# A change to a kernel

A Trainium2 kernel in Tile. Each change is traced through the code before it is run; then its result is given, and at the end why.

## The reference

~~~python
import jax
import jax.numpy as jnp
from jax import lax
import numpy as np
D_MODEL = 1024
BATCH = 1
SEQ = 1024
DEPTH = 1
DEC_BATCH = 1
DEC_SEQ = 64
PAST_LEN = 512
CHUNK = 64
LEFT_CHUNKS = 8
BAND = 512
N_HEADS_SB = 8
N_HEADS_CB = 8
HEAD_DIM = 64
WIDTH_SB = 512
WIDTH_CB = 512
REL_CLIP = 128
Q_BLOCK = 128
EPS = 1e-6
NEG_INF = -1e30
ATTN_SCALE = 0.125
IN_COLS = 6144
SPLIT_POINTS = (512, 1024, 1536, 2048, 2560, 3072, 3584, 4096, 5120)
kernel_name = "hybrid_stickbreak_chunkband_stream_step"
def rms_norm(x, w):
    xf = x.astype(jnp.float32)
    ms = jnp.mean(xf * xf, axis=-1, keepdims=True)
    return (xf * lax.rsqrt(ms + EPS)).astype(x.dtype) * w
def project(x, norm_w, w_in, q_norm_w, k_norm_w):
    h = rms_norm(x, norm_w) @ w_in
    sb_q, sb_k, sb_v, sb_z, cb_q, cb_k, cb_v, cb_z, g_sb, g_cb = jnp.split(h, SPLIT_POINTS, axis=-1)
    lead = x.shape[:-1]
    sb_q = sb_q.reshape(lead + (N_HEADS_SB, HEAD_DIM))
    sb_k = sb_k.reshape(lead + (N_HEADS_SB, HEAD_DIM))
    sb_v = sb_v.reshape(lead + (N_HEADS_SB, HEAD_DIM))
    cb_q = rms_norm(cb_q.reshape(lead + (N_HEADS_CB, HEAD_DIM)), q_norm_w)
    cb_k = rms_norm(cb_k.reshape(lead + (N_HEADS_CB, HEAD_DIM)), k_norm_w)
    cb_v = cb_v.reshape(lead + (N_HEADS_CB, HEAD_DIM))
    return sb_q, sb_k, sb_v, sb_z, cb_q, cb_k, cb_v, cb_z, g_sb, g_cb
def stick_breaking(q, k, v, q_pos, k_pos):
    z = jnp.einsum("bqhd,bkhd->bhqk", q, k).astype(jnp.float32) * ATTN_SCALE
    causal = k_pos[None, :] < q_pos[:, None]
    log_beta = jax.nn.log_sigmoid(z)
    log_keep = jnp.where(causal, jax.nn.log_sigmoid(-z), 0.0)
    suffix = lax.cumsum(log_keep, axis=3, reverse=True) - log_keep
    w = jnp.where(causal, jnp.exp(log_beta + suffix), 0.0)
    return jnp.einsum("bhqk,bkhd->bqhd", w.astype(v.dtype), v)
def band_attention(q, k, v, q_pos, k_pos, rel_bias):
    s = jnp.einsum("...qhd,...khd->...hqk", q, k).astype(jnp.float32) * ATTN_SCALE
    rel = jnp.clip(q_pos[..., :, None] - k_pos[..., None, :], -REL_CLIP, REL_CLIP) + REL_CLIP
    bias = jnp.moveaxis(rel_bias[:, rel], 0, -3).astype(jnp.float32)
    mask = (k_pos >= 0)[..., None, None, :]
    s = jnp.where(mask, s + bias, NEG_INF)
    p = jax.nn.softmax(s, axis=-1).astype(v.dtype)
    return jnp.einsum("...hqk,...khd->...qhd", p, v)
def chunk_band(kv, nc):
    b = kv.shape[0]
    kc = kv.reshape((b, nc, CHUNK) + kv.shape[2:])
    kp = jnp.pad(kc, ((0, 0), (LEFT_CHUNKS, 0), (0, 0), (0, 0), (0, 0)))
    return jnp.concatenate([kp[:, o:o + nc] for o in range(LEFT_CHUNKS + 1)], axis=2)
def merge(x, o_sb, z_sb, o_cb, z_cb, g_sb, g_cb, w_proj_sb, w_proj_cb, w_out):
    lead = x.shape[:-1]
    b_sb = (o_sb.reshape(lead + (WIDTH_SB,)) * jax.nn.silu(z_sb)) @ w_proj_sb
    b_cb = (o_cb.reshape(lead + (WIDTH_CB,)) * jax.nn.silu(z_cb)) @ w_proj_cb
    h = jax.nn.sigmoid(g_sb) * b_sb + jax.nn.sigmoid(g_cb) * b_cb
    return x + h @ w_out
def setup_inputs(seed: int = 0) -> dict:
    key = jax.random.key(seed)
    ks = jax.random.split(key, 14)
    f = jnp.float32
    r = min(BAND, PAST_LEN)
    def nrm(k, shape, scale):
        return jax.random.normal(k, shape, f) * scale
    return {
        "x_prompt": nrm(ks[0], (BATCH, SEQ, D_MODEL), 1.0),
        "x_sample": nrm(ks[1], (DEC_BATCH, DEC_SEQ, D_MODEL), 1.0),
        "cache_sb_k": nrm(ks[2], (DEPTH, DEC_BATCH, PAST_LEN, N_HEADS_SB, HEAD_DIM), 1.0),
        "cache_sb_v": nrm(ks[3], (DEPTH, DEC_BATCH, PAST_LEN, N_HEADS_SB, HEAD_DIM), 1.0),
        "cache_cb_k": nrm(ks[4], (DEPTH, DEC_BATCH, r, N_HEADS_CB, HEAD_DIM), 1.0),
        "cache_cb_v": nrm(ks[5], (DEPTH, DEC_BATCH, r, N_HEADS_CB, HEAD_DIM), 1.0),
        "norm_w": 1.0 + nrm(ks[6], (DEPTH, D_MODEL), 0.05),
        "w_in": nrm(ks[7], (DEPTH, D_MODEL, IN_COLS), D_MODEL ** -0.5),
        "q_norm_w": 1.0 + nrm(ks[8], (DEPTH, HEAD_DIM), 0.05),
        "k_norm_w": 1.0 + nrm(ks[9], (DEPTH, HEAD_DIM), 0.05),
        "rel_bias": nrm(ks[10], (DEPTH, N_HEADS_CB, 2 * REL_CLIP + 1), 0.5),
        "w_proj_sb": nrm(ks[11], (DEPTH, WIDTH_SB, D_MODEL), WIDTH_SB ** -0.5),
        "w_proj_cb": nrm(ks[12], (DEPTH, WIDTH_CB, D_MODEL), WIDTH_CB ** -0.5),
        "w_out": nrm(ks[13], (DEPTH, D_MODEL, D_MODEL), D_MODEL ** -0.5),
    }
def reference(x_prompt, x_sample, cache_sb_k, cache_sb_v, cache_cb_k, cache_cb_v,
              norm_w, w_in, q_norm_w, k_norm_w, rel_bias, w_proj_sb, w_proj_cb, w_out):
    b, t, _ = x_prompt.shape
    tn = x_sample.shape[1]
    p = cache_sb_k.shape[2]
    r = cache_cb_k.shape[2]
    nc = t // CHUNK
    nb = t // Q_BLOCK
    keep = min(BAND, t)
    pos_p = jnp.arange(t)
    qpos_blocks = pos_p.reshape(nb, Q_BLOCK)
    cb_qpos = pos_p.reshape(nc, CHUNK)
    cb_kpos = (jnp.arange(nc)[:, None] - LEFT_CHUNKS) * CHUNK + jnp.arange((LEFT_CHUNKS + 1) * CHUNK)[None, :]
    sb_s_kpos = jnp.arange(p + tn)
    s_qpos = p + jnp.arange(tn)
    cb_s_kpos = p - r + jnp.arange(r + tn)
    y_p, y_s = x_prompt, x_sample
    sb_k_p, sb_v_p, cb_k_p, cb_v_p = [], [], [], []
    sb_k_s, sb_v_s, cb_k_s, cb_v_s = [], [], [], []
    for l in range(DEPTH):
        sq, sk, sv, sz, cq, ck, cv, cz, gs, gc = project(y_p, norm_w[l], w_in[l], q_norm_w[l], k_norm_w[l])
        qb = jnp.moveaxis(sq.reshape(b, nb, Q_BLOCK, N_HEADS_SB, HEAD_DIM), 1, 0)
        o_sb = lax.map(lambda a: stick_breaking(a[0], sk, sv, a[1], pos_p), (qb, qpos_blocks))
        o_sb = jnp.moveaxis(o_sb, 0, 1).reshape(b, t, N_HEADS_SB, HEAD_DIM)
        o_cb = band_attention(cq.reshape(b, nc, CHUNK, N_HEADS_CB, HEAD_DIM),
                              chunk_band(ck, nc), chunk_band(cv, nc),
                              cb_qpos, cb_kpos, rel_bias[l])
        o_cb = o_cb.reshape(b, t, N_HEADS_CB, HEAD_DIM)
        y_p_next = merge(y_p, o_sb, sz, o_cb, cz, gs, gc, w_proj_sb[l], w_proj_cb[l], w_out[l])
        sb_k_p.append(sk)
        sb_v_p.append(sv)
        cb_k_p.append(ck[:, t - keep:])
        cb_v_p.append(cv[:, t - keep:])
        sq2, sk2, sv2, sz2, cq2, ck2, cv2, cz2, gs2, gc2 = project(y_s, norm_w[l], w_in[l], q_norm_w[l], k_norm_w[l])
        k_all = jnp.concatenate([cache_sb_k[l].astype(sk2.dtype), sk2], axis=1)
        v_all = jnp.concatenate([cache_sb_v[l].astype(sv2.dtype), sv2], axis=1)
        o_sb2 = stick_breaking(sq2, k_all, v_all, s_qpos, sb_s_kpos)
        kb = jnp.concatenate([cache_cb_k[l].astype(ck2.dtype), ck2], axis=1)
        vb = jnp.concatenate([cache_cb_v[l].astype(cv2.dtype), cv2], axis=1)
        o_cb2 = band_attention(cq2, kb, vb, s_qpos, cb_s_kpos, rel_bias[l])
        y_s_next = merge(y_s, o_sb2, sz2, o_cb2, cz2, gs2, gc2, w_proj_sb[l], w_proj_cb[l], w_out[l])
        sb_k_s.append(sk2)
        sb_v_s.append(sv2)
        cb_k_s.append(ck2)
        cb_v_s.append(cv2)
        y_p, y_s = y_p_next, y_s_next
    return (y_p, y_s,
            jnp.stack(sb_k_p), jnp.stack(sb_v_p), jnp.stack(cb_k_p), jnp.stack(cb_v_p),
            jnp.stack(sb_k_s), jnp.stack(sb_v_s), jnp.stack(cb_k_s), jnp.stack(cb_v_s))
_drawn_inputs = setup_inputs
def setup_inputs(seed=0):
    import zlib
    import numpy as np
    out = dict(_drawn_inputs(seed))
    spreads = {}
    factors = {'cache_sb_k': 4.589, 'cache_cb_k': 3.275, 'q_norm_w': 8.0, 'rel_bias': 4.11}
    for name, (base, spread) in spreads.items():
        noise = np.random.default_rng([zlib.crc32(name.encode()), seed]).standard_normal(out[name].shape)
        drawn = base * np.exp(spread * noise) if base else spread * noise
        out[name] = jnp.asarray(drawn.astype(out[name].dtype))
    for name, factor in factors.items():
        out[name] = (out[name] * factor).astype(out[name].dtype)
    return out
~~~

## The kernel

This version passes the check below. Parts that the changes do not touch are left out, as marked.

~~~python
from contextlib import ExitStack
import concourse.bass as bass
import concourse.tile as tile
from concourse import mybir
from concourse._compat import with_exitstack
from concourse.masks import make_identity
F32 = mybir.dt.float32
F32R = mybir.dt.float32r
AF = mybir.ActivationFunctionType
OP = mybir.AluOpType
AX = mybir.AxisListType
PS = bass.MemoryType.PSUM
DR = bass.MemoryType.DRAM
D = 1024
KT = 8
NP = 1024
NS = 64
T = NP + NS
NT = 9
PAST = 512
# ... lines 21 to 24 left out
HF = T // 2
XC = [(0, 256), (256, HF)]
XO = 576
@with_exitstack
def hybrid_step_kernel(ctx: ExitStack, tc: tile.TileContext, x_prompt, x_sample, c_sbk, c_sbv, c_cbk, c_cbv,
# ... lines 30 to 32 left out
    V, A, G, TE, SP = nc.vector, nc.scalar, nc.gpsimd, nc.tensor, nc.sync
# ... lines 34 to 36 left out
    w_in, w_out, w_proj_sb, w_proj_cb = w_in[0], w_out[0], w_proj_sb[0], w_proj_cb[0]
    c_sbk, c_sbv, c_cbk, c_cbv = (a[0, 0].rearrange("t h d -> t (h d)") for a in (c_sbk, c_sbv, c_cbk, c_cbv))
    o_sbk_p, o_sbv_p, o_cbk_p, o_cbv_p, o_sbk_s, o_sbv_s, o_cbk_s, o_cbv_s = (
# ... lines 40 to 47 left out
    def tok(prompt, sample, t):
        return prompt[t * 128:(t + 1) * 128] if t < 8 else sample[:, :]
# ... lines 50 to 53 left out
        for c0, c1, n0 in ((0, 512, 0), (512, XO, NP), (XO, T, 512)):
# ... lines 55 to 58 left out
    dram = ctx.enter_context(tc.tile_pool(name="dram", bufs=1, space=DR))
    d_sbv = dram.tile([T, 512], F32, name="d_sbv")
    d_dv = dram.tile([T + PAST, 512], F32, name="d_dv")
    d_cbv = dram.tile([T, 512], F32, name="d_cbv")
# ... lines 63 to 71 left out
    def pad(pool, n):
        pool.tile([128, n // 4], F32, name=f"pad{n}", bufs=1)
# ... lines 74 to 77 left out
    wpool = ctx.enter_context(tc.tile_pool(name="wp", bufs=2))
    turn = [0]
    def shifted(pool, shape, odd):
        o = 0 if turn[0] % 2 == odd else 32
        turn[0] += 1
        t = pool.tile([128, 1056], F32R, name="wlox", bufs=2)[:, o:o + 1024]
        if len(shape) == 4:
            return t.rearrange("p (s k n) -> p s k n", s=shape[1], k=shape[2])
        return t.rearrange("p (k n) -> p k n", k=shape[1])
    class Weights:
        def __init__(self):
            self.src, self.raw, self.sp = {}, {}, {}
        def load(self, key, pool, src, shape, extra="", nx=1):
            raw = pool.tile(shape, F32, name="wraw" + extra, bufs=nx if extra else 2)
            SP.dma_start(raw, src)
            self.raw[key] = (raw, pool, shape, extra)
        def hi(self, key, cuts=1):
            raw, pool, shape, extra = self.raw[key]
            h = pool.tile(shape, F32R, name="whi" + extra, bufs=2)
# ... lines 97 to 100 left out
        def lo(self, key, eng=None):
            raw, pool, shape, extra = self.raw.pop(key)
            h = self.sp[key][0]
            l = shifted(pool, shape, 0) if extra else pool.tile(shape, F32R, name="wlo", bufs=2)
            (eng or G).tensor_tensor(out=l, in0=raw, in1=h[:].bitcast(F32), op=OP.subtract)
            self.sp[key] = (h, l)
        def split(self, key, eng=None):
            self.hi(key)
            self.lo(key, eng)
    W = Weights()
    def load_unit(j):
        c = units[j][1]
        W.load(("u", j), wpool, w_in[:, c:c + 128].rearrange("(k p) n -> p k n", p=128), [128, KT, 128])
    xpool = ctx.enter_context(tc.tile_pool(name="xn", bufs=1, side="right"))
    x0 = xpool.tile([128, 4, T], F32R, name="xa")
    xm = xpool.tile([128, 2, 4, T], F32R, name="xm")
    x3 = xpool.tile([128, 4, T], F32R, name="xb")
    pad(xpool, 128)
    xhl = [[x0[:], xm[:, 0]], [xm[:, 1], x3[:]]]
    def xk(s, k):
        return xhl[s][k // 4][:, k % 4]
    pairs = []
    for p in (0, 2):
        pairs += [("k", 512 + 128 * p, p), ("q", 128 * p, p)]
    for p in (0, 2):
        pairs += [("silu", 1536 + 128 * p, d_z["sb"][p:p + 2]), ("silu", 3584 + 128 * p, d_z["cb"][p:p + 2])]
# ... lines 127 to 181 stand in the diff
            W.load((i, h), wpool if h == 0 else natx,
                   w_in[h * 512:(h + 1) * 512, NB[i]:NB[i] + 256].rearrange("(k p) n -> p k n", p=128),
                   [128, 4, 256], "" if h == 0 else "x")
        load_x(8)
        nw8 = pn.tile([8, 128], F32, name="nw8", bufs=1)
        A.dma_start(nw8, norm_w[0:1, :].rearrange("o (k n) -> (o k) n", n=128))
        load_x(0)
# ... lines 189 to 191 left out
        load_x(2)
        half = pn.tile([128, 8], F32, name="half", bufs=1)
        G.memset(half, -0.5)
        wqk = pn.tile([128, 2, 64], F32, name="wqk", bufs=1)
        rbs = {}
        def load_rb():
            rbs[0] = p1.tile([128, 8, 257], F32, name="ck", bufs=1)
# ... lines 199 to 205 stand in the diff
        def rsqrt(dst, src, scale, n):
            G.tensor_scalar(dst, src, scale, EPS, op0=OP.mult, op1=OP.add)
            G.tensor_tensor(out=dst, in0=dst, in1=half[:src.shape[0], :n], op=OP.pow)
# ... lines 209 to 230 stand in the diff
            for hf in range(2):
                pt = psT.tile([128, 4, 128], F32, name="pt")
                for k in range(4):
                    TE.transpose(pt[:, k, :r], xn[:r, (hf * 4 + k) * 128:(hf * 4 + k + 1) * 128], ident[:r, :r])
                if t == 8:
                    s = xs[:, hf * 4:hf * 4 + 4]
                    A.activation(s[:, :, 0:64], pt[:, :, :r], AF.Copy)
                    if hf:
                        between()
                    V.tensor_tensor(out=s[:, :, 64:128], in0=pt[:, :, :r], in1=s[:, :, 0:64].bitcast(F32),
                                    op=OP.subtract)
                    continue
                h, l = (xhl[s][hf][:, :, xc(t):xc(t) + r] for s in range(2))
                A.activation(h, pt[:, :, :r], AF.Copy)
                V.tensor_tensor(out=l, in0=pt[:, :, :r], in1=h.bitcast(F32), op=OP.subtract)
        def fold(pool, ps):
            n = ps.shape[-1]
            lo = pool.tile([64, 256], F32, name="fl", bufs=1)
            A.activation(lo[:, :n], ps[64:128], AF.Copy)
            V.tensor_tensor(out=lo[:, :n], in0=ps[0:64], in1=lo[:, :n], op=OP.add)
            return lo
        def evac_nat(i, t, ps):
            r = rows(t)
            if t == 8:
                ps = fold(pn, ps)
# ... lines 256 to 273 stand in the diff
            rs = p1.tile([128, 4], F32, name="rsn", bufs=3)
            qn = p1.tile([128, 4, 64], F32, name="qn", bufs=5)
            A.activation(qn[:r].rearrange("p h d -> p (h d)"), ps[:r, :], AF.Copy)
            A.activation(sq[:r], ps[:r, :], AF.Square)
            V.tensor_reduce(ms[:r], sq[:r].rearrange("p (h d) -> p h d", d=64), axis=AX.X, op=OP.add)
            rsqrt(rs[:r], ms[:r], 1.0 / 64, 4)
            return qn, rs
        def norm_nat(i, t, qn, rs):
            r = rows(t)
            n0 = NB[i] % 512
            isk = 1 if NB[i] // 512 == 5 else 0
            V.tensor_tensor(out=qn[:r], in0=qn[:r], in1=rs[:r, :, None].to_broadcast([r, 4, 64]), op=OP.mult)
            V.tensor_tensor(out=qn[:r], in0=qn[:r], in1=wqk[:r, None, isk, :].to_broadcast([r, 4, 64]),
                            op=OP.mult)
            if isk:
                if t == 8:
                    SP.dma_start(o_cbk_s[:, n0:n0 + 256], qn[:r].rearrange("p h d -> p (h d)"))
                elif t >= 4:
                    SP.dma_start(o_cbk_p[(t - 4) * 128:(t - 3) * 128, n0:n0 + 256],
                                 qn[:r].rearrange("p h d -> p (h d)"))
        def post_nat(i, t, qn):
# ... lines 295 to 297 left out
            p0 = (c0 % 512) // 128
            if t in (8, 4):
                hl[0] = p1.tile([128, 2, 2, 576], F32R, name="hl", bufs=3)
# ... lines 301 to 309 left out
            dst = (d_kT if isk else d_qT)["cb"]
# ... lines 311 to 330 left out
        def load_raw(n):
            if n >= 2 * len(pairs):
                if n == 2 * len(pairs):
                    load_unit(0)
                return
            i, h = divmod(n, 2)
            c = pairs[i][1]
            own = n % 3 == 2
            raws[n] = (natx if own else wpool).tile([128, 4, 256], F32, name="wrawx" if own else "wraw",
                                                    bufs=1 if own else 2)
            SP.dma_start(raws[n], w_in[h * 512:(h + 1) * 512, c:c + 256].rearrange("(k p) n -> p k n", p=128))
        def presum(n):
            i, s = divmod(n, 7)
            if i >= len(pairs) or s not in (1, 4, 6):
                return
            a, b = slice(0, 128), slice(128, 256)
            r1, r2 = raws[2 * i], raws[2 * i + 1]
            def total(x, y, op):
                d = ws.tile([128, 4, 128], F32, name="ws")
                V.tensor_tensor(out=d, in0=x, in1=y, op=op)
                return d[:]
            if s == 1:
                sums[1] = total(r1[:, :, b], r2[:, :, b], OP.add)
                sums[2] = total(sums[1], r1[:, :, a], OP.subtract)
            elif s == 4:
                sums[3] = total(r1[:, :, a], r1[:, :, b], OP.subtract)
                load_raw(2 * i + 3)
            else:
                sums[4] = total(r2[:, :, a], sums[2], OP.subtract)
        def prep(n):
            i, s = divmod(n, 7)
            if i >= len(pairs):
                return
            a, b = slice(0, 128), slice(128, 256)
            r1, r2 = raws[2 * i], raws[2 * i + 1] if s else None
            if s == 0:
                src = r1[:, :, a]
            elif s == 3:
                src = r2[:, :, a]
            elif s == 5:
                src = r2[:, :, b]
            else:
                src = sums[{1: 2, 2: 1, 4: 3, 6: 4}[s]]
            shape = [128, 2, 4, 128]
            if s in (0, 3):
                t = shifted(natx, shape, 1)
            elif s in (2, 4):
                t = natx.tile(shape, F32R, name="whix", bufs=2)
            else:
                t = wpool.tile(shape, F32R, name="whi" if s == 5 else "wlo", bufs=2)
            A.activation(t[:, 0], src, AF.Copy)
            G.tensor_tensor(out=t[:, 1], in0=src, in1=t[:, 0].bitcast(F32), op=OP.subtract)
# ... lines 383 to 388 stand in the diff
            for k in range(n):
                TE.matmul(idle[:, k % 4], ident, ident, start=True, stop=True)
        beat(4)
        nwt = pn.tile([128, 8], F32, name="nwt", bufs=1)
        spread = [psF.tile([128, 512], F32, name="acc") for c in range(2)]
# ... lines 394 to 400 stand in the diff
                             nwt[:, 4 * c + k:4 * c + k + 1].to_broadcast([128, 128]), ident)
            V.tensor_copy(nw[:, c * 512:(c + 1) * 512], spread[c])
        beat(5)
        prep_s(8)
        prep_a(8)
        prep_s(0)
        prep_b(8, lambda: prep_a(0, (0,)))
# ... lines 408 to 414 left out
        pend, raw1 = [], None
# ... lines 416 to 422 left out
                prep_a(j + 1)
            if j + 2 < 8:
                prep_s(j + 2)
            if j + 5 < 8:
                load_x(j + 5)
        def product(ps, t, ns, k, n, first, last):
# ... lines 429 to 435 stand in the diff
                ps = (psA if ti % 3 == 2 and not last else psF).tile([128, 512], F32, name="acc")[:, :256]
                ns = 2 if t == 8 else 3
                steps = [(k, n) for k in range(KT) for n in range(ns)]
                if i == 0:
                    steps.sort(key=lambda e: (e[1], e[0]))
                    if ti == 0:
                        part8, steps = steps[12:], steps[:12]
                for m, (k, n) in enumerate(steps):
                    if i == 0 and m == (4, 20, 18, 14, 10, 6, 2, 0, -1)[ti]:
                        ready(ti)
                    if i == 0 and ti == 1 and m == 8:
                        for m8, e in enumerate(part8):
                            product(ps8, 8, 2, *e, False, m8 == 3)
                    product(ps, t, ns, k, n, m == 0, ti + i > 0 and m == len(steps) - 1)
                if i == 0 and ti == 0:
                    ps8 = ps
# ... lines 452 to 458 stand in the diff
                    norm_nat(*raw1)
                    pend.append(raw1[:3])
                raw1 = (i, t) + got if got else None
                if i == 0:
                    if ti == 2:
                        load_nat(1, 0)
                        load_nat(1, 1)
                        SP.dma_start(wqk[:, 0], q_norm_w[0:1, :].to_broadcast([128, 64]))
                        SP.dma_start(wqk[:, 1], k_norm_w[0:1, :].to_broadcast([128, 64]))
                if ti in (3, 6) and i > 0 or ti in (6, 7) and i == 0:
                    h = 1 if ti == (6 if i else 7) else 0
                    if i + 1 < nb:
# ... lines 471 to 502 stand in the diff
                if (i, ti) in at:
                    cache_pair("sb", at[i, ti])
                if (i - 2, ti) in at:
                    cache_pair("cb", at[i - 2, ti])
                if (i, ti) in ((1, 1), (1, 5)):
                    for s in range(2):
                        h = ti // 4
                        for c in range(2):
                            o = 512 + c * 32
                            G.tensor_copy(xhl[s][h][:, :, o:o + 32],
# ... lines 513 to 523 stand in the diff
            later.append([n, f])
        def step():
            for e in later[:]:
                e[0] -= 1
                if e[0] < 0:
                    later.remove(e)
                    e[1]()
        def stores(pair, half, c, src, dst):
            a, b = XC[c]
            for o, n0, n in pieces(half * HF + a, half * HF + b):
                pair(dst[..., n0:n0 + n], src[..., o:o + n])
        def emit(i, w, half, c, src, ps):
            kind, _, arg = pairs[i]
            n = XC[c][1] - XC[c][0]
            plain = lambda d, s: SP.dma_start(d, s)
            if kind in ("sig", "silu", "copy"):
                sg = up.tile([128, 2, 288], F32R, name="hl", bufs=HB)[:, 0].bitcast(F32)
# ... lines 541 to 545 left out
            h = up.tile([128, 2, 288], F32R, name="hl", bufs=HB)
# ... lines 547 to 549 left out
            dst = (d_kT if kind == "k" else d_qT)["sb"][p]
# ... lines 551 to 557 left out
            def out():
                pt = psF.tile([128, 512], F32, name="acc")
                ko = up.tile([128, 256], F32, name="ko", bufs=4)
                cols = slice(p * 128, (p + 1) * 128)
                first = half == 1 and c == 0
# ... lines 563 to 596 left out
        def dv_sub():
            r0, r, c, a, b = dvs.pop(0)
# ... lines 599 to 617 left out
        right = [lambda s: xhl[s][0][:, :, 0:HF], lambda s: tms[1][s], lambda s: tms[0][s],
                 lambda s: xhl[s][1][:, :, 0:HF], lambda s: tms[2][s], lambda s: tms[3][s],
                 lambda s: xhl[s][1][:, :, HF:T]]
        BANK = "1231223"
        for i in range(len(pairs)):
            bank, s1, u2, u3 = {}, {}, {}, {}
            for s in range(7):
# ... lines 625 to 635 left out
                for c, (a, b) in enumerate(XC):
                    m = b - a
                    if s < 3:
                        bank[BANK[s], c] = psB.tile([128, 512], F32, name=f"b{BANK[s]}{c}")
# ... lines 640 to 644 left out
                    if s == 0:
                        s1[c] = up.tile([128, 288], F32, name="s1")
                        A.activation(s1[c][:, :m], ps[:, :m], AF.Copy)
                    elif s in (1, 4):
                        u = up.tile([128, 288], F32, name="u2" if s == 1 else "u3")
# ... lines 650 to 664 left out
        for _ in range(3):
# ... lines 666 to 673 left out
    psT = att.enter_context(tc.tile_pool(name="at", bufs=2, space=PS))
# ... lines 675 to 704 left out
    def store_later(dst, src, n=0):
# ... lines 706 to 734 left out
    def load_v(b, p):
        src, cache, n0 = (d_dv, d_dv[NP:NP + PAST], NP + PAST) if b == "sb" else (d_cbv, c_cbv, NP)
# ... lines 737 to 759 left out
        for o, n0, m in pieces(a, b):
# ... lines 761 to 778 left out
    def run_fill():
        for j, (kind, c, args) in enumerate(units):
            wh, wl = W.sp.pop(("u", j))
            for ci, (a, b) in enumerate(CH):
                ps = psF.tile([128, 512], F32, name="acc")
                for k in range(KT):
                    for n, (w, x) in enumerate(((wh, 0), (wh, 1), (wl, 0))):
                        TE.matmul(ps[:, :b - a], w[:, k], xk(x, k)[:, a:b], start=k == 0 and n == 0,
                                  stop=k == KT - 1 and n == 2)
                        if ci == k == n == 0 and j + 1 == len(units):
                            load_og("sb", 0, late["y"])
                            late["tbx"] = ExitStack()
                            late["tbp"] = late["tbx"].enter_context(tc.tile_pool(name="tbp", bufs=1, side="right"))
# ... lines 792 to 816 left out
    def load_proj(i):
        if i < 8:
# ... lines 819 to 823 left out
            raw = wpool.tile([128, 4, 256], F32, name="wraw")
# ... lines 825 to 829 left out
    def load_og(b, ci, stage, ps=range(NPAIR)):
# ... lines 831 to 857 left out
    def proj_sb(pool):
# ... lines 859 to 862 left out
        for j, (i, ci) in enumerate(order):
            while any(e[1] <= ci for e in ogq):
                og_step(True, True)
            wh, wl = W.sp["p", i]
# ... lines 867 to 872 left out
                ps = psF.tile([128, 512], F32, name="acc")
# ... lines 874 to 896 left out
    def proj_cb(j):
# ... lines 898 to 900 left out
        wh, wl = W.sp["p", 4 + i]
# ... lines 902 to 910 left out
            ps = late["psB"].tile([128, 2, 512], F32, name=f"b{ci + 1}")
            pp = [ps[:, uu] for uu in range(2)]
        else:
            pp = [late["psA"].tile([128, 512], F32, name=f"b1{uu}") for uu in range(2)]
# ... lines 915 to 926 left out
    def kept(u, a, e):
        hh, hl = late["h"][u // 4]
        return hh[:, u % 4, a:e], hl[:, u % 4, a:e], tb(u)[:, a:e]
    def keep_hi(j):
        i, ci = divmod(j, 3)
        a, e = CH[ci]
        for u, z in ((i, 512), (i + 4, NP)):
            if a < min(e, z):
                hh, _, f = kept(u, a, min(e, z))
                A.activation(hh, f, AF.Copy)
    def keep_lo(j):
        i, ci = divmod(j, 3)
        a, e = CH[ci]
        for u, z in ((i, 512), (i + 4, NP)):
            if a < min(e, z):
                hh, hl, f = kept(u, a, min(e, z))
# ... lines 943 to 946 left out
        d = [psF.tile([128, 512], F32, name="acc")[:] for _ in range(2)]
# ... lines 948 to 958 left out
        V.tensor_tensor(out=d[1], in0=x(1, 1), in1=d[0], op=OP.subtract)
        V.tensor_tensor(out=d[0], in0=x(1, 0), in1=d[1], op=OP.subtract)
# ... lines 961 to 1036 left out
    def tr(i):
# ... lines 1038 to 1040 left out
        be, _ = st.pop(i)
# ... lines 1042 to 1130 left out
        src = d_rb[h][0:1, 127:128]
        SP.dma_start(bt, bass.AP(tensor=src.tensor, offset=src.offset, ap=[[767, 128], [1, 640]]))
# ... lines 1133 to 1159 left out
    acc, emitted = 0.0, 0
    LAG = 4
    avq = []
    for i in range(len(seq) + LAG + 2):
        m = 0
        if i < len(seq):
            b, p, t, hd = seq[i]
            if b == "cb" and p == 0 and t == 8 and hd == 0:
                sbx.close()
                yst = ExitStack()
                late["y"] = yst.enter_context(tc.tile_pool(name="ay", bufs=2))
# ... lines 1171 to 1216 left out
    late["y"] = m4.enter_context(tc.tile_pool(name="p4", bufs=2))
# ... lines 1218 to 1221 left out
    def load_ow(n, pool, name, bufs=None):
# ... lines 1223 to 1231 left out
    def prep_o(n, eng=G):
# ... lines 1233 to 1237 left out
        def total(name, x, y, op):
            d = (late["ev"][1][:, 8:12] if name is None
                 else late["ow2"].tile([128, 4, 256], F32, name=name, bufs=1)[:])
            V.tensor_tensor(out=d, in0=x, in1=y, op=op)
            return d
# ... lines 1243 to 1248 left out
        elif s in (4, 6):
# ... lines 1250 to 1253 left out
            h, l = (wpool.tile([128, 4, 256], F32R, name=x, bufs=2) for x in ("whi", "wlo"))
# ... lines 1255 to 1257 left out
        eng.tensor_tensor(out=l, in0=src, in1=h[:].bitcast(F32), op=OP.subtract)
# ... lines 1259 to 1275 left out
    psA = late["psA"] = ctx.enter_context(tc.tile_pool(name="o5", bufs=1, space=PS))
    late["psB"] = m4.enter_context(tc.tile_pool(name="p5", bufs=1, space=PS))
    tjobs = iter(())
# ... lines 1279 to 1301 left out
    psB = ctx.enter_context(tc.tile_pool(name="o6", bufs=1, space=PS))
    ow1 = late["ow"] = ctx.enter_context(tc.tile_pool(name="ow1", bufs=2))
    s1 = [ow1.tile([128, 2, 256], F32, name="s1", bufs=2) for _ in range(2)]
# ... lines 1305 to 1310 left out
    tk.append(ow1.tile([128, 2, 4, 512], F32R, name="tk3", bufs=1))
# ... lines 1312 to 1314 left out
        G.tensor_tensor(out=hs[:, :, 64:128], in0=f, in1=hs[:, :, 0:64].bitcast(F32), op=OP.subtract)
    def last_sums():
        for _ in tjobs:
# ... lines 1318 to 1321 left out
        for _ in range(3):
            next(t3)
        prep_o(3)
        for _ in t3:
# ... lines 1326 to 1329 left out
    def load_r(i, w, half, c=0, eng=A):
        cs = slice(512 * i + 256 * w, 512 * i + 256 * w + 256)
        if half is None:
            xrs[i, w, None, 0] = ow.tile([64, 256], F32, name="xs", bufs=1)
# ... lines 1334 to 1347 left out
    OB = {0: 1, 1: 2, 2: 3, 3: 1, 4: 2, 5: 2, 6: 3}
# ... lines 1349 to 1358 left out
        bank, sam = {}, {}
# ... lines 1360 to 1422 left out
                              else psF.tile([128, 512], F32, name="acc")[:, :256])
# ... lines 1424 to 1451 left out
def kernel(**inputs):
# ... lines 1453 to 1458 left out
    for name in _INS:
        a = _np.ascontiguousarray(inputs[name])
        arrays[f"in_{name}_dram"] = a
        args.append(nc.dram_tensor(f"in_{name}_dram", a.shape, mybir.dt.from_np(a.dtype),
                                   kind="ExternalInput").ap())
    for i, shape in enumerate(_OUTS):
        args.append(nc.dram_tensor(f"out_{i}_dram", shape, F32, kind="ExternalOutput").ap())
# ... lines 1466 to 1469 left out
~~~

## The check

Each version is built for the chip and then run in the instruction-level simulator with its race detector on. The run must end, and the outputs must be finite and agree with the reference within bounds. A version can fail by a data race, a semaphore race, a deadlock, NaN or inf, wrong values, a read of memory that it has not written, or a refusal by the build. The simulator fills memory that was never written with NaN and refuses most reads of bytes that still belong to an earlier tile. Tile gives a tile its slot at its first write; tiles of one tag take their slots in the order in which the code first writes them, while other ready work may be reordered; a deadlock over slots is found when the kernel is built. The race detector takes semaphore waits and drains, with what follows from them, as order. Queue order serves between TensorE's matmuls and transposes, except in the row-tile case below; on another engine it does not order a compute instruction's write after an earlier compute instruction's read, whatever the distance. It also counts as data races, when nothing orders them, two engines on one PSUM bank and 32-partition quadrant, reads included; two matmuls from different row tiles of one tiling mode into one bank and quadrant; and two Pool instructions in which different Q7 cores both read or both write the same 16 partitions, the cores being counted from each operand's start partition. A wait on an engine's compute instruction covers its earlier compute instructions. Most reads of SBUF or PSUM bytes last written under another tensor's name are refused, padding included.

## Change 1, to the kernel above

~~~diff
--- before.py
+++ after.py
@@ -127,55 +127,63 @@
     pairs += [("sig", 4096 + 128 * j, d_g["sb"][j:j + 2]) for j in range(0, KT, 2)]
     pairs += [("copy", 5120 + 128 * j, d_g["cb"][j:j + 2]) for j in range(0, 4, 2)]
     units = [("ev_act", 5120 + 128 * j, (AF.Copy, d_g["cb"][j])) for j in range(4, KT)]
-    def put_t(dst, src):
+    def put_t(dst, src, eng):
         A.activation(dst[0], src, AF.Copy)
-        V.tensor_tensor(out=dst[1], in0=src, in1=dst[0].bitcast(F32), op=OP.subtract)
+        eng.tensor_tensor(out=dst[1], in0=src, in1=dst[0].bitcast(F32), op=OP.subtract)
     def make_t(tm, pool):
         x = lambda s, h, k, c: xhl[s][h][:, k, c * HF:(c + 1) * HF].bitcast(F32)
-        def put(n, k, src):
-            put_t([tm[n][s][:, k, :HF] for s in range(2)], src)
-        def sub(a, b, k):
-            d = pool.tile([128, HF], F32, name="d")
-            V.tensor_tensor(out=d, in0=x(0, *a[:1], k, a[1]), in1=x(0, *b[:1], k, b[1]), op=OP.subtract)
-            V.tensor_tensor(out=d, in0=d, in1=x(1, *a[:1], k, a[1]), op=OP.add)
-            V.tensor_tensor(out=d, in0=d, in1=x(1, *b[:1], k, b[1]), op=OP.subtract)
+        t = lambda n, s, k: tm[n][s][:, k, :HF]
+        held, raw = [], {}
+        def put():
+            while held:
+                n, k, src = held.pop()
+                put_t([t(n, s, k) for s in range(2)], src, G if n < 2 else V)
+        def total(n, k, first, *rest):
+            d = pool().tile([128, HF], F32, name="d")
+            for op, v in rest:
+                V.tensor_tensor(out=d, in0=first, in1=v, op=op)
+                first = d
+            put()
+            held.append((n, k, d))
             return d
-        def less(h, c, d, k):
-            e = pool.tile([128, HF], F32, name="d")
-            V.tensor_tensor(out=e, in0=x(0, h, k, c), in1=d, op=OP.subtract)
-            V.tensor_tensor(out=e, in0=e, in1=x(1, h, k, c), op=OP.add)
-            return e
-        def sums_of(k):
-            d = sub((0, 1), (0, 0), k)
-            yield 0, k, d
-            d = less(1, 1, d, k)
-            yield 1, k, d
-            yield 3, k, less(1, 0, d, k)
-            yield 2, k, sub((1, 1), (0, 1), k)
-        held = None
-        for k in range(4):
-            for got in sums_of(k):
-                if held:
-                    put(*held)
-                held = got
-                yield
-        put(*held)
+        def job(n, k):
+            m, p = OP.subtract, OP.add
+            if n in (0, 2):
+                a, b = ((0, 1), (0, 0)) if n == 0 else ((1, 1), (0, 1))
+                raw[k] = total(n, k, x(0, a[0], k, a[1]), (m, x(0, b[0], k, b[1])), (p, x(1, a[0], k, a[1])),
+                               (m, x(1, b[0], k, b[1])))
+            elif n == 1:
+                total(1, k, x(0, 1, k, 1), (m, raw[k]), (p, x(1, 1, k, 1)))
+            else:
+                total(3, k, x(0, 1, k, 0), (m, t(1, 0, k).bitcast(F32)), (p, x(1, 1, k, 0)),
+                      (m, t(1, 1, k).bitcast(F32)))
+        for n, k in [(n, k) for k in range(4) for n in (0, 1)] + [(n, k) for n in (2, 3) for k in range(4)]:
+            job(n, k)
+            if (n, k) in ((1, 3), (3, 3)):
+                put()
+            yield
     psF = ctx.enter_context(tc.tile_pool(name="af", bufs=2, space=PS))
     with ExitStack() as ph:
         sx = ExitStack()
         natx = sx.enter_context(tc.tile_pool(name="natx", bufs=2))
-        pn = ph.enter_context(tc.tile_pool(name="pn", bufs=2, side="right"))
+        pn = ph.enter_context(tc.tile_pool(name="pn", bufs=2))
         p1x = ExitStack()
         p1 = p1x.enter_context(tc.tile_pool(name="p1", bufs=2))
-        psA = ph.enter_context(tc.tile_pool(name="p1acc", bufs=1, space=PS))
-        psT = ph.enter_context(tc.tile_pool(name="p1tr", bufs=2, space=PS))
-        psK = ph.enter_context(tc.tile_pool(name="p1k", bufs=1, space=PS))
+        p0x = ExitStack()
+        p0 = p0x.enter_context(tc.tile_pool(name="p0", bufs=2))
+        pad(pn, 64)
+        xs = pn.tile([128, KT, 128], F32R, name="xs", bufs=1)
+        pst = ExitStack()
+        psA = pst.enter_context(tc.tile_pool(name="p1acc", bufs=1, space=PS))
+        psT = pst.enter_context(tc.tile_pool(name="p1tr", bufs=2, space=PS))
+        psK = pst.enter_context(tc.tile_pool(name="p1k", bufs=1, space=PS))
         TO = [8] + list(range(8))
-        NB = [1024, 2560, 2816, 2048, 2304, 1280, 3072, 3328]
+        NB = [1024, 2560, 2816, 2048, 2304, 1280]
+        NV = 3072
         nb = len(NB)
         xts, xns, hl, cks = {}, {}, {}, {}
         def load_x(t):
-            xt = p1.tile([128, D], F32, name="xt", bufs=4)
+            xt = p0.tile([128, D], F32, name="xt", bufs=4)
             SP.dma_start(xt[:rows(t)], tok(x_prompt, x_sample, t))
             xts[t] = xt
         def load_nat(i, h):
@@ -199,7 +207,7 @@
             SP.dma_start(rbs[0], rel_bias[0:1].to_broadcast([128, 8, 257]))
         def make_rb(h):
             rb = rbs[0]
-            rx = p1.tile([128, 768], F32, name="rx", bufs=3)
+            rx = p1.tile([128, 768], F32, name="rx", bufs=2)
             V.tensor_scalar(rx[:, 0:512], rb[:, h, 256:257].to_broadcast([128, 512]), -1.0, None, op0=OP.mult)
             V.tensor_scalar(rx[:, 512:768], rb[:, h, 255::-1], -1.0, None, op0=OP.mult)
             SP.dma_start(d_rb[h], rx)
@@ -209,22 +217,20 @@
         rst = {}
         def prep_s(t):
             r = rows(t)
-            sq = p1.tile([128, D], F32, name="sq", bufs=1)
-            ms = p1.tile([128, 1], F32, name="ms", bufs=4)
-            rst[t] = p1.tile([128, 1], F32, name="rs", bufs=4)
+            sq = p0.tile([128, D], F32, name="sq", bufs=1)
+            ms = p0.tile([128, 1], F32, name="ms", bufs=4)
+            rst[t] = p0.tile([128, 1], F32, name="rs", bufs=4)
             A.activation(sq[:r], xts[t][:r], AF.Square, accum_out=ms[:r])
             rsqrt(rst[t][:r], ms[:r], 1.0 / D, 1)
         def prep_a(t, halves=(0, 1)):
             r = rows(t)
             if t not in xns:
-                xns[t] = p1.tile([128, D], F32, name="xn", bufs=2)
+                xns[t] = p0.tile([128, D], F32, name="xn", bufs=2)
             for hf in halves:
                 c = slice(512 * hf, 512 * hf + 512)
                 V.scalar_tensor_tensor(xns[t][:r, c], xts[t][:r, c], rst[t][:r], nw[:r, c], op0=OP.mult, op1=OP.mult)
             if halves[-1] == 1:
                 del xts[t]
-        xs = pn.tile([128, KT, 128], F32R, name="xs", bufs=1)
-        pad(pn, 224)
         def prep_b(t, between=None):
             r = rows(t)
             xn = xns.pop(t)
@@ -256,18 +262,12 @@
             c0 = NB[i]
             grp = c0 // 512
             n0 = c0 % 512
-            if grp in (2, 6):
-                v = ps if t == 8 else pn.tile([128, 256], F32, name="vst", bufs=3)
+            if grp == 2:
+                v = ps if t == 8 else pn.tile([128, 256], F32, name="vst", bufs=4)
                 if t < 8:
                     A.activation(v, ps, AF.Copy)
-                dst = d_sbv if grp == 2 else d_cbv
-                SP.dma_start(dst[t * 128:t * 128 + r, n0:n0 + 256], v[:r])
-                if grp == 2:
-                    SP.dma_start(tok(o_sbv_p, o_sbv_s, t)[:, n0:n0 + 256], v[:r])
-                elif t == 8:
-                    SP.dma_start(o_cbv_s[:, n0:n0 + 256], v[:r])
-                elif t >= 4:
-                    SP.dma_start(o_cbv_p[(t - 4) * 128:(t - 3) * 128, n0:n0 + 256], v[:r])
+                SP.dma_start(d_sbv[t * 128:t * 128 + r, n0:n0 + 256], v[:r])
+                SP.dma_start(tok(o_sbv_p, o_sbv_s, t)[:, n0:n0 + 256], v[:r])
                 return
             sq = p1.tile([128, 256], F32, name="sqn")
             ms = p1.tile([128, 4], F32, name="msn")
@@ -383,6 +383,19 @@
             blk[n] = t
             if s == 6:
                 load_raw(2 * i + 4)
+        quad, comb, made = {}, [], {}
+        def load_quad(h, w, pool, name, bufs):
+            quad[h, w] = pool.tile([128, 4, 256], F32, name=name, bufs=bufs)
+            SP.dma_start(quad[h, w], w_in[h * 512:(h + 1) * 512, NV + 256 * w:NV + 256 * w + 256]
+                         .rearrange("(k p) n -> p k n", p=128))
+        def split_quad(src):
+            n = len(comb)
+            pool, x = ((wpool, ""), (natx, "x"))[n % 2]
+            h = pool.tile([128, 4, 256], F32R, name="whi" + x, bufs=2)
+            A.activation(h, src, AF.Copy)
+            l = shifted(pool, [128, 4, 256], 0) if x else pool.tile([128, 4, 256], F32R, name="wlo", bufs=2)
+            G.tensor_tensor(out=l, in0=src, in1=h[:].bitcast(F32), op=OP.subtract)
+            comb.append((h, l))
         load_x(3)
         idle = psK.tile([128, 4, 128], F32, name="pc")
         def beat(n):
@@ -394,7 +407,7 @@
         TE.transpose(spread[0][:, 0:8], nw8, ident[:8, :8])
         V.tensor_copy(nwt, spread[0][:, 0:8])
         beat(1)
-        nw = p1.tile([128, D], F32, name="nw", bufs=1)
+        nw = p0.tile([128, D], F32, name="nw", bufs=1)
         for c in range(2):
             for k in range(4):
                 TE.transpose(spread[c][:, k * 128:(k + 1) * 128],
@@ -429,7 +442,22 @@
             w = W.sp[i, k // 4][n // (ns - 1)][:, k % 4]
             x = xs[:, k] if t == 8 else xk(n % 2, k)[:, xc(t):xc(t) + rows(t)]
             TE.matmul(ps, x, w, start=first, stop=last)
+        tms = [None] * 4
+        jobs_at = [(i, t) for i in (2, 3) for t in (0, 3, 6)] + [(4, 0), (4, 3)]
+        tq = []
+        def open_t(ns):
+            tp = sx.enter_context(tc.tile_pool(name=f"tp{ns[0]}", bufs=1, side="right"))
+            for n in ns:
+                tms[n] = [tp.tile([128, 4, XO], F32R, name=f"t{n}{s}") for s in "hl"]
+            if ns[0] == 0:
+                pad(tp, 128)
         for i in range(nb):
+            if i == 1:
+                p0x.close()
+                open_t((0, 1))
+                tqx = ExitStack()
+                tq.append(tqx.enter_context(tc.tile_pool(name="tq", bufs=2)))
+                tjobs = make_t(tms, lambda: tq[-1])
             for ti, t in enumerate(TO):
                 r = rows(t)
                 last = (i, ti) >= (nb - 1, NT - 3)
@@ -452,7 +480,7 @@
                     continue
                 if i == 0 and ti == 1:
                     evac_nat(0, 8, ps8)
-                if len(pend) >= 3 or (pend and pend[0][0] < i and ti > 3):
+                if len(pend) >= 3 or (pend and pend[0][0] < i and (ti > 3 or i == nb - 1)):
                     post_nat(*pend.pop(0))
                 got = evac_nat(i, t, ps)
                 if raw1:
@@ -471,32 +499,36 @@
                         W.split((i + 1, h), V if i == 0 and h else None)
                     if i + 2 < nb:
                         load_nat(i + 2, h)
-                    elif h == 0:
-                        load_raw(i + 2 - nb)
+                    elif i + 2 == nb:
+                        load_quad(h, 0, *((natx, "wrawx", 1) if h else (wpool, "wraw", 2)))
                 if (i, ti) == (4, 2):
                     load_rb()
                 if 0 <= 9 * i + ti - 40 < 8:
                     make_rb(9 * i + ti - 40)
-                if i >= 5 and p1x is not None and not pend and not raw1 and ti >= 3:
+                if i == nb - 1 and ti == 1:
+                    load_quad(0, 1, wpool, "wraw", 2)
+                    load_quad(1, 1, pn, "q11", 1)
+                    for h in range(2):
+                        for e in range(2):
+                            G.tensor_copy(xs[:, 4 * h:4 * h + 4, 64 * e:64 * e + 32], xhl[e][h][:, :, 0:32])
+                if i == nb - 1 and ti == 3:
+                    assert not pend and not raw1
+                    tqx.close()
                     p1x.close()
-                    p1x = None
-                    tp = sx.enter_context(tc.tile_pool(name="tp", bufs=1))
-                    pad(tp, 192)
-                    tms = [[tp.tile([128, 4, XO], F32R, name=f"t{n}{s}") for s in "hl"] for n in range(4)]
-                    ws = sx.enter_context(tc.tile_pool(name="ws", bufs=3))
-                    tq = ph.enter_context(tc.tile_pool(name="tq", bufs=3))
-                    tjobs = iter(make_t(tms, tq))
-                    tw = [3]
-                if p1x is None:
-                    tw[0] -= 1
-                    if tw[0] < 0:
-                        next(tjobs, None)
-                if (i, ti) == (nb - 1, 5):
-                    prep(0)
-                if (i, ti) == (nb - 1, 6):
-                    presum(1)
+                    open_t((2, 3))
+                    tq.append(ph.enter_context(tc.tile_pool(name="tq", bufs=2)))
+                    nu = ph.enter_context(tc.tile_pool(name="nu", bufs=2))
+                    wsx = ExitStack()
+                    wn = wsx.enter_context(tc.tile_pool(name="wn", bufs=1))
+                    split_quad(quad[0, 0])
+                if (i, ti) in jobs_at or i == nb - 1 and ti >= 6:
+                    next(tjobs)
                 if (i, ti) == (nb - 1, 7):
-                    prep(1)
+                    made[1], made[2] = (wn.tile([128, 4, 256], F32, name=f"s{n}") for n in (1, 2))
+                    V.tensor_tensor(out=made[1], in0=quad[0, 1], in1=quad[1, 1], op=OP.add)
+                    V.tensor_tensor(out=made[2], in0=made[1], in1=quad[0, 0], op=OP.subtract)
+                if (i, ti) == (nb - 1, 8):
+                    split_quad(made[2])
                 if (i, ti) in ((0, 4), (2, 3)):
                     cache_load("sb" if i == 0 else "cb")
                 at = {(1, 1): 0, (1, 4): 1, (1, 7): 2, (2, 1): 3}
@@ -513,11 +545,109 @@
                                           xs[:, 4 * h:4 * h + 4, 64 * s + 32 * c:64 * s + 32 * c + 32])
                 if (i, ti) == (1, 0):
                     V.tensor_scalar(wqk[:, 0], wqk[:, 0], -0.125, None, op0=OP.mult)
-        for _ in tjobs:
-            pass
+        pst.close()
+        psB = sx.enter_context(tc.tile_pool(name="a2p", bufs=1, space=PS))
+        def put_v(w, half, c, src):
+            n = slice(256 * w, 256 * w + 256)
+            for tt, v in enumerate(src):
+                a = half * 480 + 32 + c * 256 + 128 * tt
+                r = min(128, 512 - a) if half == 0 else 128
+                SP.dma_start(d_cbv[a:a + r, n], v[:r])
+                if half:
+                    SP.dma_start(o_cbv_p[a - 512:a - 384, n], v)
+                elif r < 128:
+                    SP.dma_start(d_cbv[NP:NP + 32, n], v[96:128])
+                    SP.dma_start(o_cbv_s[0:32, n], v[96:128])
+        def sample(w, h, ws_):
+            if h == 0:
+                made["a", w] = psF.tile([128, 512], F32, name="acc")[:, :256]
+            ps = made["a", w]
+            for k in range(4):
+                for n in range(2):
+                    TE.matmul(ps, xs[:, 4 * h + k], ws_[n][:, k], start=h == k == n == 0, stop=h == n == 1 and k == 3)
+            if h:
+                v = fold(pn, ps)
+                n = slice(256 * w, 256 * w + 256)
+                SP.dma_start(d_cbv[0:32, n], v[0:32])
+                SP.dma_start(d_cbv[NP + 32:T, n], v[32:64])
+                SP.dma_start(o_cbv_s[32:64, n], v[32:64])
+        def vst():
+            return pn.tile([128, 256], F32, name="vst", bufs=4)
+        half_of = lambda h, c: (lambda s, k, tt: xhl[s][h][:, k, (32, XO)[c] + tt * 128:(32, XO)[c] + tt * 128 + 128])
+        sum_of = lambda n: (lambda s, k, tt: tms[n][s][:, k, 32 + tt * 128:32 + tt * 128 + 128])
+        tok_of = [half_of(0, 0), None, None, half_of(1, 0), None, None, half_of(1, 1)]
+        SUM = {1: 1, 2: 0, 4: 2, 5: 3}
+        USE = (0, 1, 2, 3, 5, 6, 7)
+        bank, s1, u2 = {}, {}, {}
+        for s in range(7):
+            if s == 0:
+                split_quad(made[1])
+                split_quad(quad[1, 0])
+                sample(0, 0, comb[0])
+            elif s == 1:
+                split_quad(quad[0, 1])
+            elif s == 2:
+                V.tensor_tensor(out=quad[0, 0], in0=quad[0, 0], in1=quad[0, 1], op=OP.subtract)
+                split_quad(quad[0, 0])
+            elif s == 3:
+                V.tensor_tensor(out=made[2], in0=quad[1, 0], in1=made[2], op=OP.subtract)
+                split_quad(quad[1, 1])
+                load_raw(0)
+                load_raw(1)
+                sample(0, 1, comb[3])
+            elif s == 4:
+                split_quad(made[2])
+                sample(1, 0, comb[4])
+            elif s == 5:
+                sample(1, 1, comb[6])
+                wsx.close()
+                ws = sx.enter_context(tc.tile_pool(name="ws", bufs=3, side="right"))
+                prep(0)
+                presum(1)
+            else:
+                prep(1)
+            wh, wl = comb[USE[s]]
+            x = tok_of[s] or sum_of(SUM[s])
+            for c in range(2):
+                if s < 3:
+                    bank["1231223"[s], c] = psB.tile([128, 512], F32, name=f"b{'1231223'[s]}{c}")
+                ps = bank["1231223"[s], c]
+                for tt in range(2):
+                    o = ps[:, 256 * tt:256 * tt + 256]
+                    for k in range(4):
+                        for e, (xe, w) in enumerate(((0, wh), (1, wh), (0, wl))):
+                            TE.matmul(o, x(xe, k, 2 * c + tt), w[:, k], start=s < 3 and k == e == tt == 0,
+                                      stop=k == 3 and e == 2, skip_group_check=True)
+                two = lambda v: (v[:, 0:256], v[:, 256:512])
+                if s == 0:
+                    s1[c] = nu.tile([128, 512], F32, name="s1")
+                    A.activation(s1[c], ps, AF.Copy)
+                elif s == 1:
+                    u2[c] = nu.tile([128, 512], F32, name="u2")
+                    V.tensor_tensor(out=u2[c], in0=ps, in1=s1[c], op=OP.add)
+                elif s == 3:
+                    v = [vst() for _ in range(2)]
+                    for tt, o in enumerate(two(ps)):
+                        A.activation(v[tt], o, AF.Copy)
+                    put_v(0, 0, c, v)
+                elif s == 4:
+                    v = [vst() for _ in range(2)]
+                    for tt in range(2):
+                        V.tensor_tensor(out=v[tt], in0=two(ps)[tt], in1=two(s1[c])[tt], op=OP.add)
+                    for tt in range(2):
+                        V.tensor_tensor(out=v[tt], in0=two(bank["3", c])[tt], in1=v[tt], op=OP.add)
+                    put_v(1, 1, c, v)
+                elif s == 5:
+                    V.tensor_tensor(out=s1[c], in0=ps, in1=s1[c], op=OP.add)
+                    put_v(1, 0, c, two(s1[c]))
+                elif s == 6:
+                    V.tensor_tensor(out=u2[c], in0=ps, in1=u2[c], op=OP.add)
+                    put_v(0, 1, c, two(u2[c]))
+                if s < 4 and 2 * s + c < 5:
+                    next(tjobs)
+        assert not list(tjobs)
     with ExitStack() as ph:
-        up = ph.enter_context(tc.tile_pool(name="a2u", bufs=3, side="right"))
-        psB = ph.enter_context(tc.tile_pool(name="a2p", bufs=1, space=PS))
+        up = ph.enter_context(tc.tile_pool(name="a2u", bufs=3))
         LEAD, HB = 5, 4
         later = []
         def soon(n, f):
~~~

### Trace

**Step 1. The hunks in order.**
- `put_t` takes an engine. `make_t` becomes a generator of 16 jobs, with tag "d" taken from `pool()`.
- Pools: `pn` moves to the left side, `p0` splits off `p1`, and `xs` moves up. The PSUM pools go into `pst`. `NB` drops to 6 entries.
- `rx` goes to 2 buffers, and the `p0` tags cover sq, ms, rs, xn, xt and nw.
- `evac_nat` loses the cb-v branch, and `vst` goes to 4.
- `load_quad`, `split_quad` and `open_t` are new. The loop schedule is new.
- A seven-product block computes cb-v on `psB` banks b10..b31, with `sample` on psF "acc".
- `up` moves left, and `psB` moves into `sx`.

**Step 2. Job count.** Does each `next(tjobs)` find a job, and does the final assert hold? `jobs_at` has 8 entries: (2,0), (2,3), (2,6), (3,0), (3,3), (3,6), (4,0), (4,3). They run (0,0),(1,0)...(0,3),(1,3). Then `i == nb - 1 and ti >= 6` gives 3: (2,0), (2,1), (2,2). `s < 4 and 2 * s + c < 5` gives 5: (2,3) and (3,0)..(3,3). The total is 16. The generator then ends with nothing more, so `list(tjobs)` is empty.

**Step 3. The "d" ring, 2 buffers.** Job (0,0) takes slot 0. Job (1,0) takes slot 1 and reads `raw[0]` in slot 0, and `put()` then reads slot 0. Job (0,1) takes slot 0, whose readers all stand earlier. Job (1,3) ends with `put()`, so `held` is empty when `tqx.close()` comes at (5,3). Job (3,k) reads `t(1, 0, k)` and `t(1, 1, k)`, which were put by then. Job (2,3) is put inside job (3,0), before product 4. GpSimd takes the n < 2 subtraction with SBUF operands only, which is legal. The ring holds.

**Step 4. Do the sums still have their values?** T0 = X(0,1)-X(0,0). T1 = X(1,1)-T0. T2 = X(1,1)-X(0,1). T3 = X(1,0)-T1, where T1 is read back as hi plus lo. The loss is at the level of the split itself. These match the old sums.

**Step 5. Drain of `pend` for the assert at (5,3).** The steady length is 3, with one pop and one append per trip. At (5,0): pop to 2, append (4,7) to 3, `raw1` None since column 1280 is group 2. At (5,1): 2. At (5,2): 1. At (5,3): 0. The assert passes. `make_rb` index 7 falls at 9*5+2-40 = 7, so it runs at (5,2), before `p1x.close()`. `cache_pair("cb")` last runs at (4,1), before `load_rb` at (4,2).

**Step 6. Raw weight slots.** "wraw" (2): quad[0,0] at (4,3) goes over raw (4,0), split at (3,3). quad[0,1] at (5,1) goes over raw (5,0), split at (4,3). `load_raw(0)` and `load_raw(1)` at s=3 go over quad[0,0] and quad[0,1], both last read at s=2. "wrawx" (1): quad[1,0] at (4,6) follows `W.split((5, 1))` in the same trip. No slot waits on a later reader. Who loads raws[2] is not in the printed lines, but it was not in the removed lines either.

**Step 7. Split weight slots.** comb: 0 = r1a, 1 = S2 (`made[2]`), 2 = S1, 3 = r2a, 4 = r1b, 5 = S3, 6 = r2b, 7 = S4. Even entries use wpool, odd ones natx, two slots each, so comb n needs n-4 finished. comb4 at s=1 needs comb0, last used s=0. comb5 at s=2 needs comb1, used s=1. comb6 at s=3 needs comb2, used s=2. comb7 at s=4 needs comb3, whose product and `sample(0, 1, comb[3])` are in s=3. prep(0) at s=5 takes comb5's wlox slot, used s=4. prep(1) at s=6 takes comb4's wlo slot, last used by `sample(1, 0, comb[4])` at s=4. All are free. `made[2]` is rewritten at s=3 after its split at (5,8), and it is last read at s=4 before `wsx.close()` at s=5.

**Step 8. The algebra.** Banks "1231223".
- Bank 1: X00·r1a + X10·r2a = first columns, half 0, written at s=3 as `put_v(0, 0`.
- Bank 2 at s=4: P6+P7, plus `s1` (P1), plus bank 3 (P5) = second columns, half 1.
- At s=5 bank 2 gains T3·r2b. T3 has the opposite sign to the usual T4, so adding is right: second columns, half 0.
- Bank 3 at s=6: P5+P3 plus `u2` = P1+P6: first columns, half 1.

USE = (0,1,2,3,5,6,7) and SUM pick those operands. The values are right.

**Step 9. Accumulate bits.** `start=s < 3 and k == e == tt == 0` fires once per bank. The Trainium skill's PSUM page says `first_mm` clears the bits of the whole 2 KiB bank, and later matmuls overwrite where the bit is clear. So tt=1's first matmul overwrites its columns 256..511, and s=3..6 add. Both groups use disjoint columns, which is the allowed form. VectorE reads one PSUM input per instruction, and `bank["3", c]` is paired with SBUF `v`.

**Step 10. Token rows.** `half_of` reads columns 32..543 or 576..1087; `sum_of` reads 32..543, inside the written HF = 544. In `put_v` half 0, a runs 32, 160, 288, 416. At 416 r = 96, and rows 96..127 go to sample 0..31. Half 1 starts at 480+32 = 512. Left over are prompt 0..31 and sample 32..63. `xs` gets prompt 0..31 at 64e..64e+31 at (5,1), after the t=8 matmuls of (5,0), and keeps sample 32..63 beside it. `fold` adds hi and lo rows, and `sample` stores exactly these. d_cbv, o_cbv_p and o_cbv_s are covered without gap. The psF tile of `sample` lives from s=0 to s=3, then another from s=4 to s=5; nothing printed needs both slots between.

**Step 11. Pool nesting and PSUM.** Left: natx, pn, p1, p0; p0 closes at i=1, tq opens, tq and p1 close at (5,3), then tq, nu, wn. Right: xpool, tp0, tp2, ws. Each printed close is of the top. PSUM: psF 2 + psB 6 = 8 banks after `pst.close()`. `up` now stands above natx on the left, so `sx` must close after that block; the closing line is left out.

**Step 12. Space at s=0.** xpool 69760, tp0 36992, tp2 36864, wpool 24576, natx 20736. pn: 4096 xs + 4096 vst + 4096 q11 + 1024 fl + about 1150 small. tq 4352, nu 8192, wn 8192. Sum about 224130 bytes, plus hidden constants. That is above 208 KiB (212992). Is it refused? The old second phase already held 69760 + 45312 + 73920 + 6144 + at least 23680 of `up` = 218816, and it built, so 212992 is not the bound here. Against 224 KiB = 229376 the new sum fits by about 5 KB less the hidden constants. While `p1` is open the printed tags give about 220 KB; the hidden tags prevent a total.

**Step 13. Other uses of changed names.** `put_t` now needs three arguments, and its only printed caller passes them. Further callers would be in lines left out. `xs`, `rst` and `xns` are used only while p0 or pn is open.

**Step 14. Weighing.** No printed line leads to a fault. The riskiest new access is the reuse of split-weight slots under the seven products, closed by `USE` together with the order in which `split_quad` is called. The residual risks are SBUF space and the hidden close of `sx`. The forecast is a pass.

Verdict before the run: it passes the check (chance of passing: 80 in 100).

### Result

The version passed the check. It also gave the right result on a Trainium2 chip.

## Why change 1 passed

A near version gave wrong values:

~~~text
output 0 (1, 1024, 1024): relative error 2.208e-01 (under 2e-2 is asked for); farthest at (0, 909, 896): -1.7267990112304688 for 0.6283776164054871
output 1 (1, 64, 1024): relative error 1.169e-06 (under 2e-2 is asked for); farthest at (0, 0, 65): 1.0030725002288818 for 1.0030640363693237
output 2 (1, 1, 1024, 8, 64): relative error 7.270e-07 (under 2e-2 is asked for); farthest at (0, 0, 466, 6, 4): 2.2818119525909424 for 2.2818048000335693
output 3 (1, 1, 1024, 8, 64): relative error 6.373e-07 (under 2e-2 is asked for); farthest at (0, 0, 216, 6, 48): -2.4039015769958496 for -2.4039082527160645
[cut]
~~~

From that version to this one (the hunks that bear on the fault; 11 others are left out):

~~~diff
--- before.py
+++ after.py
@@ -491,19 +508,20 @@
                 if i == nb - 1 and ti == 1:
                     load_quad(0, 1, wpool, "wraw", 2)
+                    load_quad(1, 1, pn, "q11", 1)
+                    for h in range(2):
+                        for e in range(2):
+                            G.tensor_copy(xs[:, 4 * h:4 * h + 4, 64 * e:64 * e + 32], xhl[e][h][:, :, 0:32])
                 if i == nb - 1 and ti == 3:
                     assert not pend and not raw1
+                    tqx.close()
                     p1x.close()
-                    tp = sx.enter_context(tc.tile_pool(name="tp", bufs=1))
-                    pad(tp, 192)
-                    tms = [[tp.tile([128, 4, XO], F32R, name=f"t{n}{s}") for s in "hl"] for n in range(4)]
+                    open_t((2, 3))
+                    tq.append(ph.enter_context(tc.tile_pool(name="tq", bufs=2)))
+                    nu = ph.enter_context(tc.tile_pool(name="nu", bufs=2))
                     wsx = ExitStack()
                     wn = wsx.enter_context(tc.tile_pool(name="wn", bufs=1))
-                    tq = ph.enter_context(tc.tile_pool(name="tq", bufs=3, side="right"))
-                    load_quad(1, 1, wn, "q11", 1)
-                    tjobs = make_t(tms, tq)
                     split_quad(quad[0, 0])
-                if i == nb - 1 and ti >= 3:
-                    for _ in range((1, 1, 2, 1, 2, 1)[ti - 3]):
-                        next(tjobs)
+                if (i, ti) in jobs_at or i == nb - 1 and ti >= 6:
+                    next(tjobs)
                 if (i, ti) == (nb - 1, 7):
                     made[1], made[2] = (wn.tile([128, 4, 256], F32, name=f"s{n}") for n in (1, 2))
@@ -530,13 +548,15 @@
         pst.close()
         psB = sx.enter_context(tc.tile_pool(name="a2p", bufs=1, space=PS))
-        nu = ph.enter_context(tc.tile_pool(name="nu", bufs=2, side="right"))
         def put_v(w, half, c, src):
-            r0 = half * 512 + c * 256
-            n0 = 256 * w
+            n = slice(256 * w, 256 * w + 256)
             for tt, v in enumerate(src):
-                a = r0 + 128 * tt
-                SP.dma_start(d_cbv[a:a + 128, n0:n0 + 256], v)
+                a = half * 480 + 32 + c * 256 + 128 * tt
+                r = min(128, 512 - a) if half == 0 else 128
+                SP.dma_start(d_cbv[a:a + r, n], v[:r])
                 if half:
-                    SP.dma_start(o_cbv_p[a - 512:a - 384, n0:n0 + 256], v)
+                    SP.dma_start(o_cbv_p[a - 512:a - 384, n], v)
+                elif r < 128:
+                    SP.dma_start(d_cbv[NP:NP + 32, n], v[96:128])
+                    SP.dma_start(o_cbv_s[0:32, n], v[96:128])
         def sample(w, h, ws_):
             if h == 0:
@@ -548,10 +568,12 @@
             if h:
                 v = fold(pn, ps)
-                SP.dma_start(d_cbv[NP:T, 256 * w:256 * w + 256], v[:NS])
-                SP.dma_start(o_cbv_s[:, 256 * w:256 * w + 256], v[:NS])
+                n = slice(256 * w, 256 * w + 256)
+                SP.dma_start(d_cbv[0:32, n], v[0:32])
+                SP.dma_start(d_cbv[NP + 32:T, n], v[32:64])
+                SP.dma_start(o_cbv_s[32:64, n], v[32:64])
         def vst():
             return pn.tile([128, 256], F32, name="vst", bufs=4)
-        half_of = lambda h, c: (lambda s, k, tt: xhl[s][h][:, k, c * XO + tt * 128:c * XO + tt * 128 + 128])
-        sum_of = lambda n: (lambda s, k, tt: tms[n][s][:, k, tt * 128:tt * 128 + 128])
+        half_of = lambda h, c: (lambda s, k, tt: xhl[s][h][:, k, (32, XO)[c] + tt * 128:(32, XO)[c] + tt * 128 + 128])
+        sum_of = lambda n: (lambda s, k, tt: tms[n][s][:, k, 32 + tt * 128:32 + tt * 128 + 128])
         tok_of = [half_of(0, 0), None, None, half_of(1, 0), None, None, half_of(1, 1)]
         SUM = {1: 1, 2: 0, 4: 2, 5: 3}
~~~

The delicate place is the token alignment of the seven products. `make_t` pairs column j with column j + `HF` (544), so every operand must keep that distance. `half_of` now starts at `(32, XO)[c]`, that is 32 or 576, and `sum_of` starts at 32. 576 - 32 = 544, so all seven operands describe the same pairs.

The near version used `c * XO` with sums from 0, so the distance was 576. Its `half_of(1, 1)` product was 32 tokens off the sums. The second-column result for half 1, built only from the half-0 product and the sums, gave columns 544..1055, starting with sample 32..63, yet was stored as rows 512..1023. Both column groups of half 1 were therefore wrong. Half 0 and the separately computed sample rows stayed right.

The message fits: output 0 is wrong and farthest at row 909, while output 1 is within 1.169e-06. The cb-v outputs are cut from it. The remaining rows are computed by `sample` from `xs`: the `G.tensor_copy` puts prompt 0..31 there, over sample 0..31, and sample 32..63 stay in place. `put_v` starts at row 32, and `r = min(128, 512 - a)` sends 32 rows to the sample. The deciding rule comes from the code.

The trace in hindsight. The forecast was right. Step 10 decided it by recounting columns and rows (416, 96, 512), with step 8 for the algebra. It listed 32..543 and 576..1087 but never tested their distance against the 544 in `make_t`, the point that the near version broke. Steps 6, 11, 12 and 13 leaned on left-out lines: who loads raws[2], where `sx` closes, the hidden constants in the space sum, and further callers of `put_t`. The pass settles that the version builds, fits in SBUF and finishes.

To carry over. When a block product combines operands from sums of two column ranges, check that each direct slice starts exactly the summing distance apart, and that the store rows follow the same columns, sample rows between prompt rows included.
